# A change to a kernel

A Trainium2 kernel in Tile for eight cores. Each change is traced through the code before it is run; then its result is given, and at the end why.

## The inputs

From the reference program:

~~~python
D_MODEL = 1024
BATCH = 1
SEQ = 256
DEPTH = 1
DEC_BATCH = 1
DEC_SEQ = 1024
PAST_LEN = 128
N_META = 16
ATTN_WIDTH = D_MODEL // 2
POOL_WIDTH = D_MODEL // 2
MIX_WIDTH = ATTN_WIDTH + POOL_WIDTH
N_ATTN_HEADS = 4
ATTN_DV = ATTN_WIDTH // N_ATTN_HEADS
ATTN_DQK = ATTN_DV // 2
QK_COLS = N_ATTN_HEADS * 2 * ATTN_DQK
POOL_WINDOWS = (2, 4, 8, 16)
N_POOL_GROUPS = len(POOL_WINDOWS)
POOL_GROUP = POOL_WIDTH // N_POOL_GROUPS
IN_COLS = 2 * QK_COLS + ATTN_WIDTH + POOL_WIDTH
D_FF = 2816
N_BUCKETS = 32
MAX_DISTANCE = 128
Q_BLOCK = 128
EPS = 1e-6
kernel_name = "hymba_diffattn_pool_macaron_encoder"
_drawn_inputs = setup_float32
def setup_float32(seed: int = 0) -> dict:
    key = jax.random.key(0)
    ks = jax.random.split(key, 32)
    f32 = jnp.float32
    def nrm(k, shape, scale):
        return jax.random.normal(k, shape, f32) * scale
    def gain(k, shape):
        return 1.0 + 0.02 * jax.random.normal(k, shape, f32)
    return {
        "x_prompt": nrm(ks[0], (BATCH, SEQ, D_MODEL), 1.0),
        "x_sample": nrm(ks[1], (DEC_BATCH, DEC_SEQ, D_MODEL), 1.0),
        "meta_tokens": nrm(ks[2], (N_META, D_MODEL), 1.0),
        "rel_bias_table": nrm(ks[3], (N_BUCKETS, N_ATTN_HEADS), 0.5),
        "norm_ffn1": gain(ks[4], (DEPTH, D_MODEL)),
        "ffn1_w_gate": nrm(ks[5], (DEPTH, D_MODEL, D_FF), D_MODEL ** -0.5),
        "ffn1_w_up": nrm(ks[6], (DEPTH, D_MODEL, D_FF), D_MODEL ** -0.5),
        "ffn1_w_down": nrm(ks[7], (DEPTH, D_FF, D_MODEL), D_FF ** -0.5),
        "norm_mix": gain(ks[8], (DEPTH, D_MODEL)),
        "w_in": nrm(ks[9], (DEPTH, D_MODEL, IN_COLS), D_MODEL ** -0.5),
        "lambda_q1": nrm(ks[10], (DEPTH, ATTN_DQK), 0.1),
        "lambda_k1": nrm(ks[11], (DEPTH, ATTN_DQK), 0.1),
        "lambda_q2": nrm(ks[12], (DEPTH, ATTN_DQK), 0.1),
        "lambda_k2": nrm(ks[13], (DEPTH, ATTN_DQK), 0.1),
        "subln_gain": gain(ks[14], (DEPTH, ATTN_DV)),
        "pool_w": nrm(ks[15], (DEPTH, N_POOL_GROUPS, POOL_GROUP, POOL_GROUP), POOL_GROUP ** -0.5),
        "pool_scale": 1.0 + 0.1 * jax.random.normal(ks[16], (DEPTH, POOL_WIDTH), f32),
        "w_out": nrm(ks[17], (DEPTH, MIX_WIDTH, D_MODEL), MIX_WIDTH ** -0.5),
        "norm_ffn2": gain(ks[18], (DEPTH, D_MODEL)),
        "ffn2_w_gate": nrm(ks[19], (DEPTH, D_MODEL, D_FF), D_MODEL ** -0.5),
        "ffn2_w_up": nrm(ks[20], (DEPTH, D_MODEL, D_FF), D_MODEL ** -0.5),
        "ffn2_w_down": nrm(ks[21], (DEPTH, D_FF, D_MODEL), D_FF ** -0.5),
        "norm_final": gain(ks[22], (D_MODEL,)),
    }
def setup_float32(seed=0):
    import zlib
    import numpy as np
    out = dict(_drawn_inputs(seed))
    spreads = {}
    factors = {'norm_ffn1': 5.617,
     'norm_mix': 2.991,
     'lambda_q1': 200.0,
     'subln_gain': 119.135,
     'norm_ffn2': 25.93,
     'norm_final': 22.502,
     'lambda_q2': 64.0,
     'lambda_k2': 33.496,
     'pool_scale': 7.147}
    for name, (base, spread) in spreads.items():
        noise = np.random.default_rng([zlib.crc32(name.encode()), seed]).standard_normal(out[name].shape)
        drawn = base * np.exp(spread * noise) if base else spread * noise
        out[name] = __import__('jax').numpy.asarray(drawn.astype(out[name].dtype))
    for name, factor in factors.items():
        out[name] = (out[name] * factor).astype(out[name].dtype)
    return out
def setup_inputs():
    return {k: jnp.asarray(v).astype(jnp.bfloat16) for k, v in setup_float32(0).items()}
~~~

## The kernel

This version passes the check below. Parts that the changes do not touch are left out, as marked.

~~~python
import math
import numpy as np
import concourse.bass as bass
import concourse.tile as tile
from concourse import mybir
from concourse.replica_groups import get_hbm_peer
BF = mybir.dt.bfloat16
FH = mybir.dt.float16
F32 = mybir.dt.float32
AF = mybir.ActivationFunctionType
ALU = mybir.AluOpType
PSUM = bass.MemoryType.PSUM
# ... lines 13 to 17 left out
NR = 162
NQ = 160
# ... lines 20 to 41 left out
def _counts():
    out = np.zeros((8, 4, NQ), np.float32)
    for r in range(8):
        for g, w in enumerate((2, 4, 8, 16)):
            for base, n, length, lo in ((16 + 128 * r, 128, 1040, 0), (16 + 32 * r, 32, 272, 128)):
                pos = base + np.arange(n)
                c = np.clip(pos + w // 2, 0, length) - np.clip(pos - w // 2, 0, length)
                out[r, g, lo:lo + n] = 1.0 / c
    return out.reshape(8, 4 * NQ)
def kernel(tc, ins, outs):
    nc = tc.nc
    act, dve, pe, pool, sp = nc.scalar, nc.vector, nc.tensor, nc.gpsimd, nc.sync
    DOWN = 0.5 / MSCALE
    with tc.tile_pool(name="const", bufs=1) as cp, tc.tile_pool(name="gu", bufs=8) as gup, tc.tile_pool(
        name="dn", bufs=4
    ) as dnp, tc.tile_pool(name="work", bufs=1) as wk, tc.tile_pool(name="rot", bufs=2) as rot:
        xs = wk.tile([128, 2, 1024], BF, name="xs", tag="hall")
# ... lines 59 to 69 stand in the diff
            ld = sp.dma_start(out=t[:, :, 0:n], in_=ins[nm][0].rearrange("(k p) f -> p k f", p=128)[:, :, c * 256:c * 256 + n])
            return t, ld
        def load_gu(pref, c, n=256):
            return [load_w(pref + nm, c, n) for nm in ("_w_gate", "_w_up")]
        def load_dn2(c):
            t = dnp.tile([128, 22, 256], BF, name="wd", tag="wd")
            ld = sp.dma_start(out=t[:], in_=ins["ffn2_w_down"][0].rearrange("(f p) d -> p f d", p=128)[:, :, c * 256:(c + 1) * 256])
            return t, ld
        gu1 = [load_gu("ffn1", c) for c in range(4)]
        idb = cp.tile([128, 128], BF, name="idb")
# ... lines 80 to 82 left out
        par_p = pid % 2
# ... lines 84 to 87 left out
        ones = cp.tile([128, 128], BF, name="ones")
# ... lines 89 to 93 left out
        G1, G2, G3, G4, GS, GP = 0, 8, 16, 24, 32, 33
        vec2 = cp.tile([30, 128], BF, name="vec2")
        o = 0
        for name, n in (("norm_mix", 8), ("norm_ffn2", 8), ("norm_final", 8), ("subln_gain", 1), ("pool_scale", 4)):
            src = ins[name][:] if len(ins[name].shape) == 1 else ins[name][0]
# ... lines 99 to 102 left out
        tab = cp.tile([32, 4], BF, name="tab")
        pool.dma_start(out=tab[:], in_=ins["rel_bias_table"][:, :])
        oh = wk.tile([32, 1472], BF, name="oh", tag="recv")
        pool.dma_start(out=oh[:, 0:1168], in_=oneh[:, bass.ds(pid * (-128) + 896, 1168)])
        pool.dma_start(out=oh[:, 1168:1472], in_=oneh[:, bass.ds(pid * (-32) + 992, 304)])
        lamv = cp.tile([128, 4, 64], BF, name="lamv")
        for i, nm in enumerate(("lambda_q1", "lambda_k1", "lambda_q2", "lambda_k2")):
            pool.dma_start(out=lamv[:, i, :], in_=ins[nm][:, :].to_broadcast([128, 64]))
        rc = cp.tile([128, 4, NQ], F32, name="rc")
# ... lines 112 to 117 stand in the diff
            lg = wk.tile([128, n], F32, name="lg" + name, tag="rm")
            act.activation(lg[:], pss, AF.Ln, bias=epsc[:], scale=1.0 / 1024)
            rs = wk.tile([128, n], F32, name="rs" + name, tag="rs")
            ex = act.activation(rs[:], lg[:], AF.Exp, scale=-0.5)
            rm = wk.tile([128, n], F32, name="rm" + name, tag="rm")
            dve.tensor_scalar(out=rm[:], in0=rs[:], scalar1=MSCALE, scalar2=None, op0=ALU.mult)
            return rs, rm, ex
        def ffn_up(src, n, chunks, stats, emit_m, pp, fp, ko=range(8)):
            f = 0
            scales = None
            last = None
            for (wg, wu), cols in chunks:
                for j in range(cols // 128):
# ... lines 131 to 140 left out
                    last = act.activation(sg[:], t1[:], AF.Silu)
# ... lines 142 to 144 left out
            with tc.issue_after(last.ins):
                act.preload_act_table_set(LNEXP)
        N2 = 2 * NR
        xT = wk.tile([128, 8, 2, NR], BF, name="xT", tag="big0")
        xg = wk.tile([128, 8, N2], FH, name="xg", tag="big1")
        sqx = wk.tile([128, 8, N2], BF, name="sqx", tag="h1")
        m = wk.tile([128, 11, 2, NR], FH, name="m", tag="m")
# ... lines 152 to 158 stand in the diff
        dve.tensor_copy(gv[:, 0:8], pv[:, 0:8])
        pp_cm = tc.tile_pool(name="psg1", bufs=4, space=PSUM)
        pp = pp_cm.__enter__()
        f1_cm = tc.tile_pool(name="f1", bufs=2)
        f1 = f1_cm.__enter__()
        with tc.tile_pool(name="ps0", bufs=3, space=PSUM) as pt_:
            pts = []
            for k0, k1 in ((0, 3), (3, 6), (6, 8)):
                pt = pt_.tile([128, 3, 2, NR], BF, name="pt")
# ... lines 168 to 175 left out
            def stats1():
# ... lines 177 to 179 left out
                rs, rm, ex = rms_scale(pss[:], N2, "1")
# ... lines 181 to 183 left out
            def side_work():
                pv2 = psl.tile([128, 38], BF, name="pv2", tag="pl")
                pe.transpose(pv2[:, 0:29], vec2[0:29, :], idb[0:29, 0:29])
                dve.tensor_copy(gv[:, 8:37], pv2[:, 0:29])
                dve.tensor_scalar(out=gs8[:], in0=gv[:, GS:GS + 1], scalar1=0.8, scalar2=None, op0=ALU.mult)
                lsb = wk.tile([4, 1472], BF, name="lsb", tag="xch")
                for i in range(0, 1472, 512):
                    n = min(512, 1472 - i)
                    pl = psl.tile([128, 512], F32, name="pl")
                    pe.matmul(pl[0:4, 0:n], lhsT=tab[:], rhs=oh[:, i:i + n], start=True, stop=True)
                    dve.tensor_copy(lsb[:, i:i + n], pl[0:4, 0:n])
                lineS = nc.dram_tensor("bias_line_s", [4, 1168], BF)
# ... lines 196 to 204 stand in the diff
            epso = cp.tile([128, 1], F32, name="epso")
            def lambda_work():
                lp = cp.tile([128, 2, 64], F32, name="lp")
                lsum = cp.tile([128, 2], F32, name="lsum")
                lam = cp.tile([128, 3], F32, name="lam")
                dve.tensor_tensor(out=lp[:], in0=lamv[:, 0::2, :], in1=lamv[:, 1::2, :], op=ALU.mult)
                dve.tensor_reduce(out=lsum[:], in_=lp[:], axis=mybir.AxisListType.X, op=ALU.add)
                le = cp.tile([128, 2], F32, name="le")
                act.activation(le[:], lsum[:], AF.Exp)
                dve.scalar_tensor_tensor(out=lam[:, 0:1], in0=le[:, 0:1], scalar=0.2, in1=le[:, 1:2], op0=ALU.add, op1=ALU.subtract)
                act.activation(lam[:, 2:3], lam[:, 0:1], AF.Abs)
# ... lines 216 to 223 stand in the diff
                    if c < 4:
                        yield gu1[c], 256
                    else:
                        yield gu1[c], 256 if c < 5 else 128
                    if c == 0:
                        for i in range(2):
                            t = dnp.tile([128, 11, 512], BF, name="wd1", tag="wd")
                            sp.dma_start(out=t[:], in_=ins["ffn1_w_down"][0].rearrange("(f p) d -> p f d", p=128)[:, :, i * 512:(i + 1) * 512])
                            dn1.append(t)
                        gu1.append(load_gu("ffn1", 4))
# ... lines 234 to 240 stand in the diff
            def emit_m1(f, t2, sg):
                for i, off in ((0, par_d * NR), (1, NR - par_d * NR)):
                    dve.tensor_tensor(out=m[:, f, i, :], in0=t2[:, bass.ds(off, NR)], in1=sg[:, bass.ds(off, NR)], op=ALU.mult)
            ffn_up(xg, N2, chunks1(), stats1, emit_m1, pp, f1)
        f1_cm.__exit__(None, None, None)
        pp_cm.__exit__(None, None, None)
        lambda_work()
        h1 = wk.tile([128, 8, NR], F32, name="h1", tag="h1")
        ug = wk.tile([128, 8, NR], FH, name="ug", tag="ug")
# ... lines 250 to 255 stand in the diff
            for d in range(8):
                ps = pd.tile([128, NR], F32, name="psd")
                for f in range(11):
                    pe.matmul(ps[:], lhsT=dn1[d // 4][:, f, d % 4 * 128:d % 4 * 128 + 128], rhs=m[:, f, 1, :], start=f == 0, stop=f == 10)
                act.activation(xch[:, d, :], ps[:], AF.Copy, scale=DOWN)
            for arm in tc.SwitchCoreId([mybir.EngineType.Pool], n=128):
                peer = get_hbm_peer(arm.pa)
                for i in range(4):
                    cc.remote_dma(
                        recv[:, 2 * i:2 * i + 2, :], xch[:, 2 * i:2 * i + 2, :], remote_sem=cc.sems[i],
                        pid=peer.peer_pid, routing_id=peer.peer_routing_id, dma_engine_mask=peer.peer_dma_mask,
# ... lines 267 to 275 stand in the diff
            ps = pd.tile([128, NR], F32, name="psd")
            for f in range(11):
                pe.matmul(ps[:], lhsT=dn1[d // 4][:, f, d % 4 * 128:d % 4 * 128 + 128], rhs=m[:, f, 0, :], start=f == 0, stop=f == 10)
            dve.scalar_tensor_tensor(out=h1[:, d, :], in0=ps[:], scalar=DOWN, in1=r2[:, d, :], op0=ALU.mult, op1=ALU.add)
            dve.tensor_scalar(out=ug[:, d, :], in0=h1[:, d, :], scalar1=gv[:, G2 + d:G2 + d + 1], scalar2=None, op0=ALU.mult)
            sq = rot.tile([128, NR], BF, name="sqh")
            act.activation(sq[:], h1[:, d, :], AF.Square)
            if sq_prev is not None:
# ... lines 284 to 289 stand in the diff
        vs, vp = vsp[:, 0, :], vsp[0:34, 1, :]
        pT = wk.tile([128, 4, NR], FH, name="pT")
        hsrc = wk.tile([128, 4, 34], FH, name="hsrc")
        kall = wk.tile([128, 8, 4, NR], FH, name="kall", tag="big0")
        vall = wk.tile([128, 8, 512], FH, name="vall", tag="big1")
        vpt = wk.tile([128, 2, 512], FH, name="vpt", tag="xp1")
        vma = wk.tile([16, 512], FH, name="vma")
        hall = wk.tile([128, 10, 4, 34], FH, name="hall", tag="hall")
        dve.memset(hall[:, 9], 0.0)
        ms_cm = tc.manual_schedule(engines={mybir.EngineType.PE, mybir.EngineType.DVE, mybir.EngineType.Activation, mybir.EngineType.Pool})
        ms_cm.__enter__()
        cx_cm = tc.collective(replica_groups=GROUPS, shared_outs=[kall[:], vall[:], vpt[:], vma[:], hall[:, 1:9]], sems=6)
        cx = cx_cm.__enter__()
        def gather(i, dst, src, pat):
            cx.remote_dma_broadcast_einops(dst, src, remote_sem=cx.sems[i], repeat=pat)
            cx.wait_inc(cx.sems[i], 16, acquire=[dst])
# ... lines 306 to 313 stand in the diff
                pe.matmul(ph[h][:], lhsT=win[2 + h // 2][:, k, h % 2 * 128:h % 2 * 128 + 128], rhs=ug[:, k, :], start=k == 0, stop=False)
            if k == 3:
                pe.matmul(pss[:], lhsT=ones[:], rhs=sq_prev[:], start=False, stop=True)
        rs2, _, _ = rms_scale(pss[:], NR, "2")
        for h in range(4):
            pe.matmul(ph[h][:], lhsT=win[2 + h // 2][:, 7, h % 2 * 128:h % 2 * 128 + 128], rhs=ug[:, 7, :], start=False, stop=True)
            dve.tensor_tensor(out=kT[:, h, :], in0=ph[h][:], in1=rs2[:], op=ALU.mult)
        gather(0, kall[:], kT[:], "R p h t -> S p R h t")
        pc = psl.tile([128, 2], F32, name="pc", tag="pl")
        rsc = wk.tile([128, 2], F32, name="rsc")
        for h in range(4):
            pk = pp.tile([128, NR], F32, name="pk")
# ... lines 326 to 332 left out
        for i, (t, n, c0) in enumerate(((vs, 128, 0), (vp, 34, 128))):
# ... lines 334 to 336 left out
                    pe.matmul(pvv[0:n, j * 256:(j + 1) * 256], lhsT=ug[:, k, c0:c0 + n], rhs=win[4 + j][:, k, :], start=k == 0, stop=k == 7)
            act.activation(t[0:n, :], pvv[0:n, :], AF.Copy, scale=rsc[0:n, i:i + 1])
            if i == 0:
                gather(1, vall[:], vs, "R p f -> S p R f")
# ... lines 341 to 348 stand in the diff
        h2 = wk.tile([128, 8, NQ], F32, name="h2", tag="h2")
# ... lines 350 to 365 stand in the diff
                        for c in range(2):
                            r = slice(64 * c, 64 * c + 64)
                            for h in range(4):
                                b = 32 * (3 - h)
                                pe.matmul(S[b:b + 32, c, 16:272].rearrange("p (r j) -> p r j", r=8), lhsT=qT[r, h, 0:32], rhs=kall[r, :, h, 128:160], start=True, stop=True, tile_position=(64 * c, b))
                                pe.matmul(S[b:b + 32, c, 0:16], lhsT=qT[r, h, 0:32], rhs=kall[r, :, h, 160:162], start=True, stop=True, tile_position=(64 * c, b))
                        for h in range(4):
                            for c in range(2):
# ... lines 374 to 380 stand in the diff
                            pe.matmul(self.S[c][:, b, :].rearrange("p (r j) -> p r j", r=4), lhsT=qT[r, self.h, 32:160], rhs=kall[r, 4 * b:4 * b + 4, self.h, 0:128], start=True, stop=True)
                def soft(self, c):
                    S, h = self.S[c], self.h
                    L = at.tile([128, 1040], F32, name="L")
                    mm = at.tile([128, 2], F32, name="mm")
                    self.P[c] = at.tile([128, 1040], FH, name=f"P{c}")
                    if h is None:
# ... lines 388 to 393 left out
                        P = self.P[c]
# ... lines 395 to 401 left out
                def diags(self):
                    if self.h is None:
                        for c in range(2):
                            dve.tensor_tensor(out=self.s[:, c:c + 1], in0=self.sc[c][:, 0:1], in1=self.sc[c][:, 1:2], op=ALU.add)
                    al = at.tile([128, 2], F32, name="al")
                    dve.reciprocal(out=al[:], in_=self.s[:])
                    dve.tensor_tensor(out=al[:], in0=al[:], in1=coef[:], op=ALU.mult)
                    self.dg = []
                    for c in range(2):
# ... lines 411 to 437 stand in the diff
                    if self.h is None:
                        for h in range(4):
                            for j in range(2):
                                i = pe.matmul(po[:, 0, 32 * h:32 * h + 32], lhsT=vpt[:, j, h * 128:(h + 1) * 128], rhs=self.aT[:, j, 32 * h:32 * h + 32], start=j == 0, stop=False)
                                first = first or i
                            pe.matmul(po[:, 0, 32 * h:32 * h + 32], lhsT=vma[:, h * 128:(h + 1) * 128], rhs=self.aT[0:16, 2, 32 * h:32 * h + 32], start=False, stop=True)
                    else:
                        h = self.h
# ... lines 446 to 473 stand in the diff
                gather(5, hall[:, 1:9], hsrc[:], "R p g t -> S p R g t")
                cx_cm.__exit__(None, None, None)
            def pool_branch():
                st = wk.tile([128, 4, 192], F32, name="st", tag="xch")
                pool.tensor_copy(st[:, :, 8:136], pT[:, :, 0:128])
                pool.tensor_copy(st[:, :, 152:184], pT[:, :, 128:160])
                pool.tensor_copy(hall[:, 0, :, 8:16].rearrange("p g (r m) -> p g r m", r=4), hall[:, 5:9, :, 32:34].rearrange("p r g m -> p g r m"))
                pool.tensor_copy(hall[:, 0, :, 24:32], hall[:, 0, :, 8:16])
                for a, d, b in ((0, 0, 8), (136, 2, 0), (144, 0, 24), (184, 2, 16)):
                    pool.tensor_copy(st[:, :, a:a + 8], hall[:, bass.ds(pid + d, 1), :, b:b + 8].squeeze(1))
                cs, width = st, 192
                for g, w in enumerate((2, 4, 8, 16)):
                    half = w // 2
                    nw = width - half
                    nx = wk.tile([128, 4, 192], F32, name=f"pl{g}", tag=("recv", "pl1")[g % 2])
                    pool.tensor_tensor(out=nx[:, g:4, 0:nw], in0=cs[:, g:4, 0:nw], in1=cs[:, g:4, half:half + nw], op=ALU.add)
                    cs, width = nx, nw
                    tmp = wk.tile([128, NQ], F32, name="ptmp")
# ... lines 492 to 569 stand in the diff
            name="psq", bufs=1, space=PSUM
        ) as pq, tc.tile_pool(name="pst", bufs=2, space=PSUM) as pt_:
            ys = [fp.tile([HG, 1026], BF, name=f"ys{g}", bufs=1) for g in range(2)]
            ya = [wk.tile([HG, 8, 1026], BF, name=f"ya{g}", tag=f"big{g}") for g in range(2)]
            cc_cm = tc.collective(replica_groups=GROUPS, shared_outs=[ya[0][:], ya[1][:]], sems=8)
            cc = cc_cm.__enter__()
            nb = 0
            def chunks2():
                for c in range(11):
                    if c >= 2:
                        gu2.append(load_gu("ffn2", c))
                    yield gu2[c], 256
            def emit_m2(f, t2, sg):
                dve.tensor_tensor(out=m2[:, f, :], in0=t2[:], in1=sg[:], op=ALU.mult)
            def stats2():
                pss = pq.tile([128, NQ], F32, name="pss3")
                for n, d in enumerate(KORD):
                    pe.matmul(pss[:], lhsT=ones[:], rhs=sq2[:, d, :], start=n == 0, stop=n == 7)
# ... lines 588 to 594 stand in the diff
                pt = pt_.tile([HG, 128], BF, name="pt")
# ... lines 596 to 602 stand in the diff
                    rs = rot.tile([HG, 1], F32, name="rsx")
                    act.activation(rs[:], lg[:], AF.Exp, scale=-0.5)
                    dve.tensor_copy(ys[g][:, 1024:1025], rs[:])
                    dve.tensor_tensor(out=ys[g][:, 1025:1026], in0=rs[:], in1=ys[g][:, 1024:1025], op=ALU.subtract)
                if hi:
                    cc.remote_dma_broadcast_einops(ya[g][:, :, lo:hi], ys[g][:, lo:hi], remote_sem=cc.sems[nb], repeat="R p f -> S p R f")
                    cc.wait_inc(cc.sems[nb], 16, acquire=[ya[g][:, :, lo:hi]])
                    nb += 1
            rsas = {}
            def out_rows(g, pairs):
                t = ya[g]
                if g not in rsas:
                    rsas[g] = fp.tile([HG, 8], F32, name="rsa")
                    dve.tensor_tensor(out=rsas[g][:], in0=t[:, :, 1024], in1=t[:, :, 1025], op=ALU.add)
                rsa = rsas[g]
                os_ = outs[1][0].rearrange("(r p) f -> p r f", p=128)
                op_ = outs[0][0].rearrange("(r p) f -> p r f", p=32)
                for q in pairs:
                    for r in (2 * q, 2 * q + 1):
                        if r in (1, 4, 7):
                            act.activation(t[:, r, 0:1024], t[:, r, 0:1024], AF.Copy, scale=rsa[:, r:r + 1])
                        else:
                            dve.tensor_scalar(out=t[:, r, 0:1024], in0=t[:, r, 0:1024], scalar1=rsa[:, r:r + 1], scalar2=None, op0=ALU.mult)
                    rr = slice(2 * q, 2 * q + 2)
                    if g == 0:
                        sp.dma_start(out=os_[0:80, rr, :], in_=t[:, rr, 0:1024])
                    else:
                        sp.dma_start(out=os_[80:128, rr, :], in_=t[0:48, rr, 0:1024])
                        sp.dma_start(out=op_[:, rr, :], in_=t[48:80, rr, 0:1024])
            pend = None
            for g in range(2):
                c0 = HG * g
                ssn = pq.tile([128, 1], F32, name="ssn", tag="pss3")
                for d in range(8):
                    ps = pp.tile([128, NQ], F32, name="psgu")
                    for f in range(22):
                        pe.matmul(ps[:, 0:HG], lhsT=dn2[d // 2][0][:, f, d % 2 * 128:d % 2 * 128 + 128], rhs=m2[:, f, c0:c0 + HG], start=f == 0, stop=f == 21)
                    h3 = rot.tile([128, HG], F32, name="h3")
                    dve.scalar_tensor_tensor(out=h3[:], in0=ps[:, 0:HG], scalar=DOWN, in1=h2[:, d, c0:c0 + HG], op0=ALU.mult, op1=ALU.add)
                    sq = rot.tile([128, HG], BF, name="sqf")
                    act.activation(sq[:], h3[:], AF.Square)
                    z = rot.tile([128, HG], BF, name="z")
                    dve.tensor_scalar(out=z[:], in0=h3[:], scalar1=gv[:, G4 + d:G4 + d + 1], scalar2=None, op0=ALU.mult)
# ... lines 646 to 654 stand in the diff
~~~

## The check

Each version is built for the chip and then run in the instruction-level simulator with its race detector on. The run must end, and the outputs must be finite and agree with the reference within bounds. A version can fail by a data race, a semaphore race, a deadlock, NaN or inf, wrong values, a read of memory that it has not written, or a refusal by the build. The simulator fills memory that was never written with NaN and refuses most reads of bytes that still belong to an earlier tile. Tile gives a tile its slot at its first write; tiles of one tag take their slots in the order in which the code first writes them, while other ready work may be reordered; a deadlock over slots is found when the kernel is built.

## Change 1, to the kernel above

~~~diff
--- before.py
+++ after.py
@@ -59,11 +59,10 @@
         xp = [wk.tile([34, 1024], BF, name=f"xp{i}", tag=f"xp{i}") for i in range(2)]
         vecs = cp.tile([38, 128], BF, name="vecs")
         sp.dma_start(out=xs[:], in_=ins["x_sample"][0].rearrange("(s p) f -> p s f", s=2))
-        act.dma_start(out=xp[0][0:32, :], in_=ins["x_prompt"][0][0:32, :])
-        sp.dma_start(out=xp[1][0:32, :], in_=ins["x_prompt"][0][32:64, :])
         act.dma_start(out=vecs[0:8, :], in_=ins["norm_ffn1"][0].rearrange("(k p) -> k p", p=128))
-        for i in range(2):
-            act.dma_start(out=xp[i][32:34, :], in_=ins["meta_tokens"][2 * i:2 * i + 2, :])
+        for i, q in enumerate((act, pool)):
+            sp.dma_start(out=xp[i][0:32, :], in_=ins["x_prompt"][0][32 * i:32 * i + 32, :])
+            q.dma_start(out=xp[i][32:34, :], in_=ins["meta_tokens"][2 * i:2 * i + 2, :])
         act.preload_act_table_set(LNEXP)
         def load_w(nm, c, n=256):
             t = gup.tile([128, 8, 256], BF, name="w", tag="w")
@@ -112,6 +111,9 @@
         pool.dma_start(out=rc[:].rearrange("p g t -> p (g t)"), in_=cnts[bass.ds(pid, 1), :].to_broadcast([128, 4 * NQ]))
         pw = cp.tile([128, 4, 128], BF, name="pw")
         pool.dma_start(out=pw[:], in_=ins["pool_w"][0].rearrange("g c d -> c g d"))
+        psc = cp.tile([128, 512], BF, name="psc")
+        pool.dma_start(out=psc[:], in_=ins["pool_scale"][:, :].to_broadcast([128, 512]))
+        pws = cp.tile([128, 4, 128], FH, name="pws")
         gv = cp.tile([128, 38], F32, name="gv")
         gs8 = cp.tile([128, 1], F32, name="gs8")
         def rms_scale(pss, n, name):
@@ -152,7 +154,7 @@
         psl_cm = tc.tile_pool(name="psl", bufs=1, space=PSUM)
         psl = psl_cm.__enter__()
         warm = psl.tile([128, 512], F32, name="pl")
-        for _ in range(32):
+        for _ in range(40):
             pe.matmul(warm[:, 0:128], lhsT=ones[:], rhs=ones[:], start=True, stop=True)
         pv = psl.tile([128, 38], BF, name="pv", tag="pl")
         pe.transpose(pv[:, 0:8], vecs[0:8, :], idb[0:8, 0:8])
@@ -196,9 +198,7 @@
                 lineP = nc.dram_tensor("bias_line_p", [4, 304], BF)
                 pool.dma_start(out=lineS[:, :], in_=lsb[:, 0:1168])
                 pool.dma_start(out=lineP[:, :], in_=lsb[:, 1168:1472])
-                pool.dma_start(out=Wr[:], in_=bass.AP(lineS, 0, [[1, 128], [1168, 4], [1, 1040]]))
-                for b in range(4):
-                    pool.dma_start(out=Wpr[32 * b:32 * b + 32, :], in_=bass.AP(lineP, (3 - b) * 304, [[1, 32], [1, 272]]))
+                bias_lines.extend((lineS, lineP))
             Wr = cp.tile([128, 4, 1040], BF, name="Wr")
             Wpr = cp.tile([128, 272], BF, name="Wpr")
             coef = cp.tile([128, 2], F32, name="coef")
@@ -216,8 +216,10 @@
                 dve.tensor_scalar(out=lam[:, 1:2], in0=lam[:, 2:3], scalar1=1.0, scalar2=None, op0=ALU.add)
                 dve.reciprocal(out=coef[:, 0:1], in_=lam[:, 1:2])
                 dve.scalar_tensor_tensor(out=coef[:, 1:2], in0=lam[:, 0:1], scalar=-1.0, in1=coef[:, 0:1], op0=ALU.mult, op1=ALU.mult)
+                dve.tensor_tensor(out=pws[:], in0=pw[:], in1=psc[:].rearrange("p (g d) -> p g d", g=4), op=ALU.mult)
                 dve.scalar_tensor_tensor(out=epso[:], in0=coef[:, 0:1], scalar=EPS, in1=coef[:, 0:1], op0=ALU.mult, op1=ALU.mult)
             dn1, dn2 = [], []
+            bias_lines = []
             win = {}
             def chunks1():
                 for c in range(6):
@@ -234,7 +236,6 @@
                     if c == 1:
                         gu1.append(load_gu("ffn1", 5, 128))
                         side_work()
-                        dn2.extend(load_dn2(i) for i in range(2))
                     if c >= 2:
                         for nm, i in {2: (("K", 2), ("K", 3)), 3: (("Q", 0), ("Q", 1)), 4: (("V", 4), ("V", 5)), 5: (("P", 6),)}[c]:
                             win[i] = load_w("w_in", i)[0]
@@ -250,6 +251,8 @@
         xch = wk.tile([128, 8, NR], F32, name="xch", tag="xch")
         recv = wk.tile([128, 8, NR], F32, name="recv", tag="recv")
         r2 = wk.tile([128, 8, NR], F32, name="r2", tag="h2")
+        pp_cm = tc.tile_pool(name="psp", bufs=4, space=PSUM)
+        pp = pp_cm.__enter__()
         pd_cm = tc.tile_pool(name="psd1", bufs=3, space=PSUM)
         pd = pd_cm.__enter__()
         with tc.collective(replica_groups=GROUPS, shared_outs=[recv[:]], sems=4, alternate_barrier_sems=True) as cc:
@@ -267,9 +270,13 @@
                     )
             for i in range(4):
                 cc.wait_inc(cc.sems[i], 16, acquire=[recv[:, 2 * i:2 * i + 2, :]])
+        lineS, lineP = bias_lines
+        pool.dma_start(out=Wr[:], in_=bass.AP(lineS, 0, [[1, 128], [1168, 4], [1, 1040]]))
+        for b in range(4):
+            pool.dma_start(out=Wpr[32 * b:32 * b + 32, :], in_=bass.AP(lineP, (3 - b) * 304, [[1, 32], [1, 272]]))
         for i in range(4):
             sl = slice(2 * i, 2 * i + 2)
-            pool.tensor_tensor(out=r2[:, sl, :], in0=recv[:, sl, :], in1=xT[:, sl, bass.ds(par_p, 1), :].squeeze(2), op=ALU.add)
+            radd = pool.tensor_tensor(out=r2[:, sl, :], in0=recv[:, sl, :], in1=xT[:, sl, bass.ds(par_p, 1), :].squeeze(2), op=ALU.add)
         pss = psl.tile([128, NR], F32, name="pss2", tag="pl")
         sq_prev = None
         for d in range(8):
@@ -284,6 +291,10 @@
                 pe.matmul(pss[:], lhsT=ones[:], rhs=sq_prev[:], start=d == 1, stop=False)
             sq_prev = sq
         win[7] = load_w("w_in", 7)[0]
+        def hold(ld, ins_):
+            tc.add_manual_dep(ld.ins, ins_.ins.name, mybir.DependencyInfo(mybir.DependencyClass.Sync, mybir.DependencyReason.DATA), reason="prefetch behind the exchange")
+        dn2.append(load_dn2(0))
+        hold(dn2[0][1], radd)
         kT = wk.tile([128, 4, NR], FH, name="kT")
         qT = wk.tile([128, 4, NQ], FH, name="qT")
         vsp = wk.tile([128, 2, 512], FH, name="vsp", tag="xp0")
@@ -306,8 +317,6 @@
         def proj(ps, i, n):
             for k in range(8):
                 pe.matmul(ps, lhsT=win[i // 2][:, k, i % 2 * 128:i % 2 * 128 + 128], rhs=ug[:, k, 0:n], start=k == 0, stop=k == 7)
-        pp_cm = tc.tile_pool(name="psp", bufs=4, space=PSUM)
-        pp = pp_cm.__enter__()
         ph = [pp.tile([128, NR], F32, name="pk") for _ in range(4)]
         for k in range(7):
             for h in range(4):
@@ -341,8 +350,8 @@
         for j in range(2):
             gather(2 + j, vpt[:, j, :], vp[16 * j:16 * j + 16, :], "R p f -> S (R p) f")
         gather(4, vma[:], vp[32:34, :], "R p f -> S (R p) f")
+        pd_cm.__exit__(None, None, None)
         pp_cm.__exit__(None, None, None)
-        pd_cm.__exit__(None, None, None)
         psl_cm.__exit__(None, None, None)
         mix = wk.tile([128, 8, NQ], FH, name="mix")
         pooled = wk.tile([128, 4, NQ], FH, name="pooled")
@@ -350,16 +359,16 @@
         xg2 = wk.tile([128, 8, NQ], FH, name="xg2", tag="ug")
         sq2 = wk.tile([128, 8, NQ], BF, name="sq2", tag="xch2")
         gated = []
-        with tc.tile_pool(name="psA", bufs=2, space=PSUM) as pA, tc.tile_pool(name="psO", bufs=2, space=PSUM) as pO, tc.tile_pool(
-            name="psS", bufs=2, space=PSUM
-        ) as pS, tc.tile_pool(name="att", bufs=2) as at:
+        with tc.tile_pool(name="psO", bufs=2, space=PSUM) as pO, tc.tile_pool(name="psS", bufs=2, space=PSUM) as pS, tc.tile_pool(
+            name="psA", bufs=2, space=PSUM
+        ) as pA, tc.tile_pool(name="att", bufs=2) as at:
             Lm = at.tile([128, 2, 4, 16], F32, name="Lm", bufs=1)
             mmin = at.tile([128, 2, 4], F32, name="mmin", bufs=1)
             class Item:
                 def __init__(self, h):
                     self.h, self.P, self.S = h, [None, None], [None, None]
                     self.s = at.tile([128, 2], F32, name="s")
-                def mm(self):
+                def mm(self, cs=range(2)):
                     if self.h is None:
                         S = pS.tile([128, 2, 512], F32, name="S")
                         self.S = [S, S]
@@ -374,7 +383,7 @@
                                 r = slice(64 * c, 64 * c + 64)
                                 pe.matmul(S[:, c, 288 + 16 * h:304 + 16 * h], lhsT=qT[r, h, 32:160], rhs=kall[r, :, h, 160:162], start=True, stop=True)
                         return
-                    for c in range(2):
+                    for c in cs:
                         r = slice(64 * c, 64 * c + 64)
                         self.S[c] = pS.tile([128, 2, 512], F32, name="S")
                         for b in range(2):
@@ -411,27 +420,27 @@
                         t = at.tile([128, 128], FH, name=f"dg{c}")
                         dve.tensor_scalar(out=t[:], in0=idr[:], scalar1=al[:, c:c + 1], scalar2=None, op0=ALU.mult)
                         self.dg.append(t)
-                def turn(self):
-                    self.aT = at.tile([128, 9, 128], FH, name="aT")
-                    groups = [[(0, 128), (128, 128), (256, 16)]] if self.h is None else [
+                def turn(self, grp):
+                    if grp == 0:
+                        self.aT = at.tile([128, 9, 128], FH, name="aT")
+                    groups = [[(0, 128), (128, 128), (256, 16)], [], []] if self.h is None else [
                         [(16 + 128 * i, 128) for i in range(4)], [(16 + 128 * i, 128) for i in range(4, 8)], [(0, 16)]]
-                    b0 = 0
-                    self.evac = []
-                    for bl in groups:
-                        pa = pA.tile([128, 4, 128], F32, name="pa")
-                        for i, (lo, n) in enumerate(bl):
-                            for c in range(2):
-                                pe.matmul(pa[0:n, i, :], lhsT=self.P[c][:, lo:lo + n], rhs=self.dg[c][:], start=c == 0, stop=c == 1)
-                        full = sum(1 for _, n in bl if n == 128)
-                        for i0, i1, n in ((0, full, 128), (full, len(bl), 16)):
-                            if i1 > i0:
-                                self.copy(pa[0:n, i0:i1, :], self.aT[0:n, b0 + i0:b0 + i1, :], b0 == 4)
-                        b0 += len(bl)
-                def copy(self, src, dst, on_dve):
-                    if on_dve:
-                        dve.tensor_copy(dst, src)
-                    else:
-                        act.activation(dst, src, AF.Copy)
+                    bl = groups[grp]
+                    if not bl:
+                        return
+                    b0 = 4 * grp
+                    pa = pA.tile([128, 4, 128], F32, name="pa")
+                    for i, (lo, n) in enumerate(bl):
+                        for c in range(2):
+                            pe.matmul(pa[0:n, i, :], lhsT=self.P[c][:, lo:lo + n], rhs=self.dg[c][:], start=c == 0, stop=c == 1)
+                    full = sum(1 for _, n in bl if n == 128)
+                    for i0, i1, n in ((0, full, 128), (full, len(bl), 16)):
+                        if i1 > i0:
+                            src, dst = pa[0:n, i0:i1, :], self.aT[0:n, b0 + i0:b0 + i1, :]
+                            if grp == 1:
+                                self.evac1 = lambda src=src, dst=dst: dve.tensor_copy(dst, src)
+                            else:
+                                act.activation(dst, src, AF.Copy)
                 def values(self):
                     po = self.po = pO.tile([128, 4, 128], F32, name="po")
                     first = None
@@ -446,28 +455,33 @@
                         for b in range(8):
                             pe.matmul(po[:, 0, :], lhsT=vall[:, b, h * 128:(h + 1) * 128], rhs=self.aT[:, b, :], start=b == 0, stop=False)
                         pe.matmul(po[:, 0, :], lhsT=vma[:, h * 128:(h + 1) * 128], rhs=self.aT[0:16, 8, :], start=False, stop=True)
+                    return first
+                def square(self):
                     self.sq = at.tile([128, 128], BF, name="sqo")
-                    act.activation(self.sq[:], po[:, 0, :], AF.Square)
-                    return first
-                def norm(self, fill=lambda: None):
-                    po = self.po
-                    pe.matmul(po[:, 1, :], lhsT=ones[:], rhs=self.sq[:], start=True, stop=True)
-                    fill()
+                    act.activation(self.sq[:], self.po[:, 0, :], AF.Square)
+                    pe.matmul(self.po[:, 1, :], lhsT=ones[:], rhs=self.sq[:], start=True, stop=True)
+                def scale(self):
                     lg = at.tile([128, 128], F32, name="lgo")
-                    act.activation(lg[:], po[:, 1, :], AF.Ln, bias=epso[:], scale=1.0 / 128)
-                    rs = at.tile([128, 128], F32, name="rso")
-                    act.activation(rs[:], lg[:], AF.Exp, scale=-0.5)
+                    act.activation(lg[:], self.po[:, 1, :], AF.Ln, bias=epso[:], scale=1.0 / 128)
+                    self.rs = at.tile([128, 128], F32, name="rso")
+                    act.activation(self.rs[:], lg[:], AF.Exp, scale=-0.5)
+                def mixed(self):
+                    po, rs = self.po, self.rs
                     if self.h is None:
                         dst, a, b = mix[:, 0:4, 128:160], po[:, 0, :].rearrange("p (h i) -> p h i", h=4), rs[:].rearrange("p (h i) -> p h i", h=4)
                     else:
                         dst, a, b = mix[:, self.h, 0:128], po[:, 0, :], rs[:]
                     dve.scalar_tensor_tensor(out=dst, in0=a, scalar=gs8[:], in1=b, op0=ALU.mult, op1=ALU.mult)
-            def pool_projection():
+            pks = []
+            def pool_projection(g):
+                p = pA if g < 2 else pO
+                pk = p.tile([128, 4, 128], F32, name="pk", tag="pa" if g < 2 else "po")
+                pk = pk[:].rearrange("p a b -> p (a b)")[:, 0:NR]
+                proj(pk, 12 + g, NR)
+                pks.append(pk)
+            def pool_send():
                 for g in range(4):
-                    pk = pA.tile([128, 4, 128], F32, name="pa")
-                    pk = pk[:].rearrange("p a b -> p (a b)")[:, 0:NR]
-                    proj(pk, 12 + g, NR)
-                    dve.tensor_tensor(out=pT[:, g, :], in0=pk, in1=rs2[:], op=ALU.mult)
+                    dve.tensor_tensor(out=pT[:, g, :], in0=pks[g], in1=rs2[:], op=ALU.mult)
                 for a, b in ((0, 0), (8, 120), (16, 128), (24, 152)):
                     dve.tensor_copy(hsrc[:, :, a:a + 8], pT[:, :, b:b + 8])
                 dve.tensor_copy(hsrc[:, :, 32:34], pT[:, :, 160:162])
@@ -492,78 +506,99 @@
                     pool.tensor_tensor(out=tmp[:, 0:128], in0=nx[:, g, 8 - half:136 - half], in1=rc[:, g, 0:128], op=ALU.mult)
                     pool.tensor_tensor(out=tmp[:, 128:160], in0=nx[:, g, 152 - half:184 - half], in1=rc[:, g, 128:160], op=ALU.mult)
                     pool.tensor_tensor(out=pooled[:, g, :], in0=tmp[:], in1=pT[:, g, 0:NQ], op=ALU.subtract)
-            items = [Item(None)]
+            def pool_mix():
+                for b in range(2):
+                    pg = pA.tile([128, 4, 128], F32, name="pa")
+                    for i in range(2):
+                        pe.matmul(pg[:, 2 * i:2 * i + 2, :].rearrange("p a b -> p (a b)")[:, 0:NQ], lhsT=pws[:, 2 * b + i, :], rhs=pooled[:, 2 * b + i, :], start=True, stop=True)
+                    act.activation(mix[:, 4 + 2 * b:6 + 2 * b, :], pg[:].rearrange("p (i a) b -> p i (a b)", i=2)[:, :, 0:NQ], AF.Copy)
+            acc, late = [], []
+            def w_acc(d):
+                return acc[d // 2][:, d % 2, 0:NQ] if d < 4 else late[d // 2 - 2][:, 2 * (d % 2):2 * (d % 2) + 2, :].rearrange("p a b -> p (a b)")[:, 0:NQ]
+            def w_out(ks, ds, first, last):
+                for d in ds:
+                    for k in ks:
+                        pe.matmul(w_acc(d), lhsT=wo[d // 2][0][:, k, d % 2 * 128:d % 2 * 128 + 128], rhs=mix[:, k, :], start=first and k == ks[0], stop=last and k == ks[-1])
+            def late_add(b, base):
+                dve.tensor_tensor(out=h2[:, 4 + 2 * b:6 + 2 * b, :], in0=late[b][:].rearrange("p (i a) b -> p i (a b)", i=2)[:, :, 0:NQ], in1=base[:, 4 + 2 * b:6 + 2 * b, 0:NQ], op=ALU.add)
+            items = [Item(None)] + [Item(h) for h in range(4)]
             items[0].mm()
+            items[1].mm((0,))
             items[0].soft(0)
             items[0].soft(1)
+            pool_projection(0)
+            pool_projection(1)
+            items[1].mm((1,))
+            pool_projection(2)
+            pool_projection(3)
             for i in range(5):
                 cur = items[i]
-                nxt = None
-                if i < 4:
-                    nxt = Item(i)
-                    items.append(nxt)
-                    nxt.mm()
+                prev = items[i - 1] if i else None
+                nxt = items[i + 1] if i < 4 else None
+                if nxt:
                     nxt.soft(0)
-                if i == 0:
-                    pool_projection()
-                    pool_branch()
+                if prev:
+                    prev.square()
+                if i == 4:
+                    prev.scale()
                 cur.diags()
+                cur.turn(0)
+                cur.turn(1)
+                cur.turn(2)
+                if prev and i < 4:
+                    prev.scale()
+                if i == 3:
+                    pool_mix()
+                if i < 3:
+                    items[i + 2].mm((0,))
                 if nxt:
                     nxt.soft(1)
+                if i < 3:
+                    items[i + 2].mm((1,))
+                if i == 0:
+                    pool_send()
+                    pool_branch()
                 if i == 4:
-                    acc = [pS.tile([128, 2, 512], F32, name="S") for _ in range(2)]
-                    def w_out(ks, ds):
-                        for k in ks:
-                            for d in ds:
-                                pe.matmul(acc[d // 2][:, d % 2, 0:NQ], lhsT=wo[d // 2][0][:, k, d % 2 * 128:d % 2 * 128 + 128], rhs=mix[:, k, :], start=k == 4, stop=k == 3)
-                    def w_late(d, ks):
-                        for k in ks:
-                            pe.matmul(late[d // 2 - 2][:, 2 * (d % 2):2 * (d % 2) + 2, :].rearrange("p a b -> p (a b)")[:, 0:NQ], lhsT=wo[d // 2][0][:, k, d % 2 * 128:d % 2 * 128 + 128], rhs=mix[:, k, :], start=k == ks[0], stop=k == ks[-1])
-                    def late_add(b, base):
-                        dve.tensor_tensor(out=h2[:, 4 + 2 * b:6 + 2 * b, :], in0=late[b][:].rearrange("p (i a) b -> p i (a b)", i=2)[:, :, 0:NQ], in1=base[:, 4 + 2 * b:6 + 2 * b, 0:NQ], op=ALU.add)
-                    w_out((4, 5, 6, 7, 0, 1), range(4))
-                cur.turn()
+                    prev.mixed()
+                if i:
+                    cur.evac1()
                 if i == 4:
-                    w_out((2,), range(4))
+                    w_out((2,), range(4), False, False)
+                    late.append(pO.tile([128, 4, 128], F32, name="po"))
+                    w_out((4, 5, 6, 7, 0, 1, 2), (4, 5), True, True)
+                    late_add(0, h1)
                 first = cur.values()
-                if i == 4:
-                    late = [pA.tile([128, 4, 128], F32, name="pa") for _ in range(2)]
-                    w_late(4, (4, 5, 6, 7, 0, 1, 2))
-                    cur.norm(lambda: [w_late(d, (4, 5, 6, 7, 0, 1, 2)) for d in (5, 6, 7)] + [late_add(b, h1) for b in range(2)])
-                else:
-                    cur.norm()
+                if prev and i < 4:
+                    prev.mixed()
+                if i == 3:
+                    acc.extend(pS.tile([128, 2, 512], F32, name="S") for _ in range(2))
+                    w_out((4, 5, 6, 7, 0, 1), range(4), True, False)
                 if i == 0:
                     wo = [load_w("w_out", j) for j in range(4)]
-                    gated += wo
-                    gu2 = []
-                    for c in range(2):
-                        gu2.append(load_gu("ffn2", c))
-                        gated += gu2[-1]
-                    for j in range(2, 4):
-                        dn2.append(load_dn2(j))
-                        gated.append(dn2[-1])
-                    for _, ld in gated:
-                        tc.add_manual_dep(ld.ins, first.ins.name, mybir.DependencyInfo(mybir.DependencyClass.Sync, mybir.DependencyReason.DATA), reason="prefetch behind the exchange")
-                if i == 3:
-                    for g in range(4):
-                        pg = pA.tile([128, 4, 128], F32, name="pa")
-                        pg = pg[:].rearrange("p a b -> p (a b)")[:, 0:NQ]
-                        pe.matmul(pg, lhsT=pw[:, g, :], rhs=pooled[:, g, :], start=True, stop=True)
-                        dve.tensor_scalar(out=mix[:, 4 + g, :], in0=pg, scalar1=gv[:, GP + g:GP + g + 1], scalar2=None, op0=ALU.mult)
+                    gu2 = [load_gu("ffn2", c) for c in range(2)]
+                    dn2.extend(load_dn2(j) for j in range(1, 4))
+                    for _, ld in wo + gu2[0] + gu2[1] + dn2[1:]:
+                        hold(ld, first)
+            cur.square()
+            late.append(pA.tile([128, 4, 128], F32, name="pa"))
+            w_out((4, 5, 6, 7, 0, 1, 2), (6, 7), True, True)
+            cur.scale()
+            late_add(1, h1)
+            cur.mixed()
             def finish(d):
-                act.activation(sq2[:, d, :], h2[:, d, :], AF.Square)
-                (pool if d % 2 else dve).tensor_scalar(out=xg2[:, d, :], in0=h2[:, d, :], scalar1=gv[:, G3 + d:G3 + d + 1], scalar2=None, op0=ALU.mult)
-            for d in range(4):
-                w_out((3,), (d,))
-            for d in range(4, 8):
-                w_late(d, (3,))
-            for d in range(4):
-                dve.tensor_tensor(out=h2[:, d, :], in0=acc[d // 2][:, d % 2, 0:NQ], in1=h1[:, d, 0:NQ], op=ALU.add)
-                finish(d)
+                act.activation(sq2[:, d:d + 2, :], h2[:, d:d + 2, :], AF.Square)
+                for e, dd in ((dve, d), (pool, d + 1)):
+                    e.tensor_scalar(out=xg2[:, dd, :], in0=h2[:, dd, :], scalar1=gv[:, G3 + dd:G3 + dd + 1], scalar2=None, op0=ALU.mult)
+            w_out((3,), (4, 5), True, True)
+            w_out((3,), range(4), False, True)
+            w_out((3,), (6, 7), True, True)
+            late_add(0, h2)
+            finish(4)
             for b in range(2):
-                late_add(b, h2)
-                finish(4 + 2 * b)
-                finish(5 + 2 * b)
+                dve.tensor_tensor(out=h2[:, 2 * b:2 * b + 2, :], in0=acc[b][:, :, 0:NQ], in1=h1[:, 2 * b:2 * b + 2, 0:NQ], op=ALU.add)
+                finish(2 * b)
+            late_add(1, h2)
+            finish(6)
         m2 = wk.tile([128, 22, NQ], FH, name="m2", tag="m")
         HG = NQ // 2
         with tc.tile_pool(name="fin", bufs=2) as fp, tc.tile_pool(name="psg2", bufs=4, space=PSUM) as pp, tc.tile_pool(
@@ -588,7 +623,7 @@
                 rs3, rm3, ex = rms_scale(pss[:], NQ, "3")
                 act.preload_act_table_set(SILU)
                 return rs3, rm3
-            KORD = tuple(range(8))
+            KORD = (4, 5, 0, 1, 2, 3, 6, 7)
             ffn_up(xg2, NQ, chunks2(), stats2, emit_m2, pp, fp, KORD)
             def back(g, d, z, sq, ssn):
                 nonlocal nb
@@ -596,7 +631,7 @@
                 pe.transpose(pt[:], z[:], idb[:])
                 pe.matmul(ssn[0:HG, 0:1], lhsT=sq[:], rhs=ones[:, 0:1], start=d == 0, stop=d == 7)
                 dve.tensor_copy(ys[g][:, 128 * d:128 * d + 128], pt[:])
-                lo, hi = {1: (0, 256), 3: (256, 512), 5: (512, 768), 7: (768, 1026)}.get(d, (0, 0))
+                lo, hi = ({3: (0, 512), 5: (512, 768), 7: (768, 1026)}, {1: (0, 256), 3: (256, 512), 5: (512, 768), 6: (768, 896), 7: (896, 1026)})[g].get(d, (0, 0))
                 if d == 7:
                     lg = rot.tile([HG, 1], F32, name="lgx")
                     act.activation(lg[:], ssn[0:HG, :], AF.Ln, bias=epsc[0:HG], scale=1.0 / 1024)
@@ -646,9 +681,10 @@
                     if pend:
                         back(*pend)
                     pend = (g, d, z, sq, ssn)
-                    if g == 1 and d >= 5:
-                        out_rows(0, ((0,), (1,), (2, 3))[d - 5])
+                    if g == 1 and d >= 6:
+                        out_rows(0, (d - 6,))
             back(*pend)
             cc_cm.__exit__(None, None, None)
+            out_rows(0, (2, 3))
             out_rows(1, range(4))
             ms_cm.__exit__(None, None, None)
~~~

### Trace

1. Hunks in order.
   - Loads: `xp` moves to sp, `meta_tokens` to act and pool.
   - New const tiles `psc`, `pws`.
   - 40 warm matmuls.
   - `Wr`/`Wpr` loads move behind the exchange through `bias_lines`.
   - `pws` product in `lambda_work`.
   - `dn2` prefetch moved and held on `radd`.
   - `psp` opens before `psd1`; exits swapped.
   - Attention pools reordered; `mm(cs)`, `turn(grp)`, `evac1`, `square`/`scale`/`mixed` split.
   - `pool_projection(g)` uses tags `pa` and `po`; `pool_mix`, `w_out`, `late` rewritten.
   - Loop reordered; `finish` takes pairs; `KORD` permuted; `back` ranges and `out_rows` timing changed.

2. Front loads. i=0 loads prompt rows 0:32 and meta 0:2; i=1 loads rows 32:64 and meta 2:4. All 34 rows of each `xp[i]` are written as before. Plain copies are legal from any of these queues.

3. `pws`. `pw` is [c, g, d]; `psc` holds column g*128+d on every partition, so the product scales output channel d of group g. The old code applied `gv[:, GP + g]` on output partition d. Scaling a column of lhsT scales that output row, so the algebra agrees. `psc` and `pw` are loaded before `lambda_work`, and `pws` is written there before `pool_mix` reads it.

4. Bias lines. Are the names alive? `bias_lines = []` runs before `ffn_up` drives `chunks1`, whose c == 1 trip calls `side_work`; the unpack comes later. The DMAs into `lineS`/`lineP` precede the reads in code, and the tensors are the same handles, so the recorded dependency remains. The largest index is 127 + 3*1168 + 1039 = 4670, below 4672. `Wr` is loaded before `soft` reads it.

5. PSUM before attention: `psl` 1, `psp` 4, `psd1` 3 banks, 8 in all. `psd1` now opens last and exits first, a proper nesting. In attention: `psO` 2, `psS` two tiles of 2 banks, `psA` 2, again 8.

6. `wd` slots. `dn1` takes two of four, `dn2[0]` the third, `dn2[1]` the fourth, `dn2[2:]` the `dn1` slots after the down projection. `hold(dn2[0][1], radd)` makes the load wait for a Pool add that needs only the exchange and `xT`. No cycle.

7. `pa` slots, trip 0. `pk0` takes a, `pk1` takes b. Item 0's `turn(0)` needs a, but `pk0`'s reader is the DVE multiply in `pool_send`, written later. Deadlock? PE stands at `turn(0)`; Act stands at its copy. DVE goes on: `items[1].soft(0)`, `diags`, `items[1].soft(1)`, then `pool_send`. The S[1] matmuls for that `soft(1)` were issued by `items[1].mm((1,))` before the loop. Its `L` is the fourth use of two slots and waits only for item 0's `soft(1)`, earlier on Act. Part of `soft` is left out; no printed line makes its DVE part wait for its own exp. So DVE reaches `pool_send`, frees a and b, and PE resumes.

8. `pa` slots later. Trip 1: b, a, b. Trip 2: three again. Trip 3: three again, then `pool_mix` wants a slot twice; one is held by `turn(1)` until `evac1`, which is written after `pool_mix`. DVE before that `evac1` holds item 4's `soft(0)`, `diags`, `soft(1)`; both S tiles of item 4 were issued in trip 2. DVE arrives without PE, so that slot comes free. The other slot comes free with `turn(2)`'s Act copy. Trip 4: three again; then `late[1]` takes a slot freed by `turn(2)`'s Act copy or by `evac1`.

9. `po` slots. `pk2`, `pk3` occupy both; item 0's `values` comes after `pool_send`, their reader. Item 2's `po` reuses item 0's, released by `mixed` in trip 1. In trip 4, `late[0]` takes item 2's slot, released by `mixed` in trip 3. Item 4's `po` takes item 3's, whose `prev.mixed()` is written before `values`. That wait is met by DVE, which needs only item 3's `scale`, already written.

10. S slots. Item 0 slot 0; item 1 slots 1 and 0; items 2 to 4 follow after the `soft` that frees each. `acc` is first written in trip 3 after both of item 4's `soft` calls. The five `s` tiles share two slots, taken at first write: item 2's in trip 1, after item 0's `diags`.

11. Accumulation. `acc` gives d=0 and d=1 separate banks; start is on k=4 and stop on k=3, with k=2 between, so the sum runs over all eight. `late[0]` holds d=4 and d=5 in one bank. The Trainium skill's PSUM page says a start clears the bank's written bits and not its data. Here d is the outer loop, so d=4 is complete when d=5 starts. `late_add(0, h1)` reads the seven-term sum before the k=3 pass starts afresh; `late_add(0, h2)` adds that. Same for `late[1]`. `po[:, 1]` starting beside `po[:, 0]` is likewise harmless.

12. Reads of `mix`. k=0 is item 1 (mixed in trip 2), k=1 item 2 (trip 3, before `w_out`), k=2 item 3 (trip 4, before `w_out`), k=3 item 4 (after the loop). Columns 128:160 come from item 0 in trip 1. k=4..7 come from `pool_mix`, shape [128, 2, 160] on both sides.

13. Operands. `late_add` and the `acc` add each take one PSUM input on DVE. Pool's `finish` half reads SBUF only. `finish` is called for 4, 0, 2, 6, covering all eight, and `KORD` is a permutation.

14. Output. Group 0 broadcasts three pieces (512, 256, 258 columns), group 1 five (256, 256, 256, 128, 130); 3 + 5 = 8 equals `sems=8`. Each is sent after the copies of its columns. `out_rows(0, ...)` covers 0, 1, then 2 and 3; group 0's last wait is written in g=1, d=0.

15. Space, per partition in attention. gu 32768, dn 45056, hall and xp 8192, big0/big1 32832, h1 and m 12320, xch/recv/h2 15552, ug/pl1/xch2 8224, Wr/Wpr 8864. Mix to vma about 9056, rm/rs 2592, rc/pw/psc/pws 5632, small tiles about 3424, rot about 2112, att about 25700. The sum is about 212,320, against about 208 KiB. It fits by some hundreds of bytes; left-out tiles could alter that, and no printed line shows an excess.

16. No fault is established. The riskiest accesses are item 0's `turn(0)` behind `pk0` and `pool_mix` beside the slot that `evac1` frees; DVE reaches both releases through matmuls issued earlier. The 2 KiB growth of the const pool is the remaining doubt. A pass is forecast.

Verdict before the run: it passes the check (chance of passing: 75 in 100).

### Result

The version passed the check.

## Why change 1 passed

A near version read memory that it had not written, or went out of bounds:

~~~text
concourse.bass_interp.WorkerFailure: Worker process crashed during simulation: 3 (exit code 1), 5 (exit code 1), 6 (exit code 1), 8 (exit code 1)
Worker 3 raised RuntimeError: Attempt to read data for sbuf tensor mix_1594 (id: 124) accessed memory that's partially uninitialized
(The other workers' errors are in this exception's `raised`, and on stderr.)
~~~

From that version to this one:

~~~diff
--- before.py
+++ after.py
@@ -569,9 +569,9 @@
                     late_add(0, h1)
                 first = cur.values()
+                if prev and i < 4:
+                    prev.mixed()
                 if i == 3:
                     acc.extend(pS.tile([128, 2, 512], F32, name="S") for _ in range(2))
                     w_out((4, 5, 6, 7, 0, 1), range(4), True, False)
-                if prev and i < 4:
-                    prev.mixed()
                 if i == 0:
                     wo = [load_w("w_out", j) for j in range(4)]
~~~

The likeliest place to break was the early partial product `w_out((4, 5, 6, 7, 0, 1), range(4), True, False)` in trip 3. Its k=1 operand is `mix[:, 1, :]`. Columns 128:160 of it are written in trip 1, when item 0's `mixed` fills `mix[:, 0:4, 128:160]`. Columns 0:128 come only from `items[2]`, whose `h` is 1, and `prev` is `items[2]` in trip 3. The line that keeps it right is `prev.mixed()` under `if prev and i < 4`, which stands before the `if i == 3` block that calls `w_out`.

In the near version that call stood after `w_out`. The only lines that differ are those two, and the run stopped with `mix_1594` "partially uninitialized". That fits: 32 columns of the k=1 row existed and 128 did not. The message names the tensor but not the matmul. In trip 3 the moved call passes only this `w_out`, and of the rows that it reads `prev.mixed()` writes only k=1, so the k=1 matmuls are the readers.

The deciding rule comes from the code's order and the message: a read gets a dependency only on writes that precede it in the code, so a matmul written ahead of its producer does not wait for it. The other rows hold: k=0 is written in trip 2, and k=4 to 7 by `pool_mix()` earlier in trip 3.

On a chip. No chip run of this version is shown, and a pass in the simulator leaves that open.

The trace in hindsight. The forecast was right. Step 12 decided it: "k=1 item 2 (trip 3, before `w_out`)" is the order the near version lacked.

Step 15 is false at "rm/rs 2592": each holds 324 × 4 = 1296 bytes, padded to 1312 like the other entries, so 2624, and the listed sum rises by 32 to about 212,352, still under about 212,800.

Step 8's "DVE arrives without PE" left out Act, whose `pool_mix` copies precede item 4's `soft(1)` exponent; it rested, like step 7, on left-out lines of `soft`. Step 10 also used them for where `s` is written. Step 4 rested on the builder tracking DRAM writes. Step 15's total included unseen tiles. The pass settles these for the build and the simulator.

To carry over. When an accumulation is moved earlier in a software-pipelined loop, list for each slice it reads the trip and the line that writes it, and check that the write falls in an earlier trip or that its line stands above the read in the same trip.
